# A change to a kernel

A Trainium2 kernel in raw Bass. Each change is traced through the code before it is run; then its result is given, and at the end why.

## The inputs

From the reference program:

~~~python
D_MODEL = 2048
BATCH = 1
SEQ = 512
DEPTH = 1
SB_HEADS = 16
SB_HEAD_DIM = 128
SB_WIDTH = SB_HEADS * SB_HEAD_DIM
SB_BLOCK = 128
GDN_HEADS = 16
GDN_KEY_DIM = 128
GDN_VAL_DIM = 128
GDN_QK_WIDTH = GDN_HEADS * GDN_KEY_DIM
GDN_V_WIDTH = GDN_HEADS * GDN_VAL_DIM
GDN_CONV = 4
GDN_CONV_DIM = 2 * GDN_QK_WIDTH + GDN_V_WIDTH
GDN_CHUNK = 64
IN_WIDTH = 4 * SB_WIDTH + 2 * GDN_QK_WIDTH + 2 * GDN_V_WIDTH + 2 * GDN_HEADS + 2 * D_MODEL
NORM_EPS = 1e-6
L2_EPS = 1e-6
kernel_name = "hybrid_stickbreaking_gated_deltanet_adaln"
_drawn_inputs = setup_inputs
def setup_inputs(seed: int = 0) -> dict:
    key = jax.random.key(seed)
    ks = jax.random.split(key, 16)
    f32 = jnp.float32
    x = jax.random.normal(ks[0], (BATCH, SEQ, D_MODEL), f32)
    c = jax.random.normal(ks[1], (BATCH, D_MODEL), f32)
    w_ada = jax.random.normal(ks[2], (DEPTH, D_MODEL, 3 * D_MODEL), f32) * D_MODEL ** -0.5
    b_ada = jax.random.normal(ks[3], (DEPTH, 3 * D_MODEL), f32) * 0.02
    norm_w = 1.0 + 0.02 * jax.random.normal(ks[4], (DEPTH, D_MODEL), f32)
    w_in = jax.random.normal(ks[5], (DEPTH, D_MODEL, IN_WIDTH), f32) * D_MODEL ** -0.5
    gdn_conv_w = jax.random.normal(ks[6], (DEPTH, GDN_CONV, GDN_CONV_DIM), f32) * GDN_CONV ** -0.5
    gdn_a_log = jnp.log(jax.random.uniform(ks[7], (DEPTH, GDN_HEADS), f32, 1.0, 16.0))
    dt = jnp.exp(jax.random.uniform(ks[8], (DEPTH, GDN_HEADS), f32, jnp.log(1e-3), jnp.log(1e-1)))
    gdn_dt_bias = dt + jnp.log(-jnp.expm1(-dt))
    gdn_norm_w = 1.0 + 0.02 * jax.random.normal(ks[9], (DEPTH, GDN_VAL_DIM), f32)
    w_proj_sb = jax.random.normal(ks[10], (DEPTH, SB_WIDTH, D_MODEL), f32) * SB_WIDTH ** -0.5
    w_proj_gdn = jax.random.normal(ks[11], (DEPTH, GDN_V_WIDTH, D_MODEL), f32) * GDN_V_WIDTH ** -0.5
    w_out = jax.random.normal(ks[12], (DEPTH, D_MODEL, D_MODEL), f32) * D_MODEL ** -0.5
    final_norm_w = 1.0 + 0.02 * jax.random.normal(ks[13], (D_MODEL,), f32)
    return {"x": x, "c": c, "w_ada": w_ada, "b_ada": b_ada, "norm_w": norm_w, "w_in": w_in,
            "gdn_conv_w": gdn_conv_w, "gdn_a_log": gdn_a_log, "gdn_dt_bias": gdn_dt_bias,
            "gdn_norm_w": gdn_norm_w, "w_proj_sb": w_proj_sb, "w_proj_gdn": w_proj_gdn,
            "w_out": w_out, "final_norm_w": final_norm_w}
def setup_inputs(seed=0):
    import zlib
    import numpy as np
    out = dict(_drawn_inputs(seed))
    spreads = {}
    factors = {'b_ada': 3.0, 'norm_w': 5.316, 'gdn_norm_w': 26.137, 'final_norm_w': 7.954}
    for name, (base, spread) in spreads.items():
        noise = np.random.default_rng([zlib.crc32(name.encode()), seed]).standard_normal(out[name].shape)
        drawn = base * np.exp(spread * noise) if base else spread * noise
        out[name] = __import__('jax').numpy.asarray(drawn.astype(out[name].dtype))
    for name, factor in factors.items():
        out[name] = (out[name] * factor).astype(out[name].dtype)
    return out
~~~

## The kernel

This version passes the check below. Parts that the changes do not touch are left out, as marked.

~~~python
import concourse.bass as bass
from concourse import mybir
from contextlib import ExitStack
F32 = mybir.dt.float32
F32R = mybir.dt.float32r
ACT = mybir.ActivationFunctionType
ALU = mybir.AluOpType
AXIS = mybir.AxisListType
P = 128
D = 2048
T = 512
KT = D // P
TT = T // P
HEADS = 16
HALF = KT // 2
SB_COL, GDN_COL = 0, 4 * D
BA_COL = 8 * D
# ... lines 18 to 24 left out
GDN_ORDER = (1, 0, 2, 3)
# ... lines 26 to 34 left out
class Steps:
    def __init__(self, eng, sem):
        self.eng, self.sem, self.base, self.n = eng, sem, 0, 0
    def done(self, ins):
        self.n += 1
        ins.then_inc(self.sem, 1)
        self.eng.wait_ge(self.sem, self.base + self.n)
# ... lines 42 to 44 left out
    def leave(self, rounds):
        assert self.n == self.per_round, f"{self.sem}: {self.n} steps a round"
        self.base, self.n = 0, self.kept + rounds * self.per_round
def hybrid_layer(nc, x, c, w_ada, b_ada, norm_w, w_in, conv_w, a_log, dt_bias, gdn_norm_w,
                 w_proj_sb, w_proj_gdn, w_out, final_norm_w, sb_part, gdn_gate, g_rows, out):
    ctx = ExitStack()
    with ctx:
        def sem(name):
            return ctx.enter_context(nc.semaphore(name))
        def keep(name, shape, dt=F32):
            return ctx.enter_context(nc.sbuf_tensor(name, shape, dt))
        act_hi = keep("act_hi", [P, KT, T], F32R)
        act_lo = keep("act_lo", [P, KT, T], F32R)
        w_raw = keep("w_raw", [P, 2, HALF, P])
        w_hi = keep("w_hi", [P, 2, HALF, P], F32R)
        w_lo = keep("w_lo", [P, 2, HALF, P], F32R)
        ident = keep("ident", [P, P])
        ones = keep("ones", [P, P])
# ... lines 63 to 70 left out
        cols = keep("cols", [P, 72])
        conv_cols = keep("conv_cols", [P, HEADS, 4, 3])
        stats = keep("stats", [P, HEADS, 5, TT])
        mod1 = keep("mod1", [P, KT])
        silu_c = keep("silu_c", [P, KT])
        eps_col = keep("eps_col", [P, 1])
        lnscale_col = keep("lnscale_col", [P, 1])
        zero_col = keep("zero_col", [P, 1])
        C_COL, NORM_COL, SHIFT_COL, SCALE_COL, GNORM_COL = 0, 16, 32, 48, 64
        def scope(tensors):
            with ExitStack() as s:
# ... lines 82 to 89 stand in the diff
            ("gl_tok", [P, 2, TT, HEADS], F32), ("lnb", [P, TT, HEADS], F32),
            ("gg", [P, 2, TT, HEADS], F32), ("gt_sb", [P, P], F32)])
        branch = [("branch_hi", [P, HEADS, T], F32R), ("branch_lo", [P, HEADS, T], F32R)]
        SW = T + 3 * P + 2 * P + P
        with ExitStack() as s:
            branch_hi, branch_lo = [s.enter_context(nc.sbuf_tensor(n, sh, dt)) for n, sh, dt in branch]
# ... lines 96 to 101 left out
            (y_cv, s_tmp, zt_g, kq, v_act, sq, rows, q_dec, k_dec, nkbg, v_beta, nt_l, x_ev, t_m, tt_m,
             intra, v_new, state, zg_g, nt_c, t_c, sub_n, sub_both, sub_p, hcols, hconv, hg) = scope([
                ("y_cv", [P, T], F32), ("s_tmp", [P, T], F32), ("zt_g", [P, T], F32), ("kq", [P, 2, T], F32),
                ("v_act", [P, T], F32), ("sq", [P, T], F32), ("rows", [P, 2, T], F32), ("q_dec", [P, T], F32),
# ... lines 106 to 113 left out
            (merge_in, merge_t, gate_w, gate_acc, gate_row) = scope([
                ("merge_in", [P, 2, 2, T], F32), ("merge_t", [P, T], F32), ("gate_w", [P, 2, D], F32),
                ("gate_acc", [P, D], F32), ("gate_row", [P, D], F32)])
        sub_t, sub_tt = sub_both[:, :, 0, :], sub_both[:, :, 1, :]
        x_res, fin_row, junk, ss_o, r_o = scope([
            ("x_res", [P, TT, D], F32), ("fin_row", [P, D], F32), ("junk", [P, T], F32),
            ("ss_o", [P, TT, TT], F32), ("r_o", [P, 2, TT], F32)])
        bank = [ctx.enter_context(nc.psum_tensor(f"bank{b}", [P, T], F32)) for b in range(8)]
        slab_loaded = [sem("slab_loaded0"), sem("slab_loaded1")]
        hi_ready, lo_ready, slab_used = sem("hi_ready"), sem("lo_ready"), sem("slab_used")
        unit_read = [sem("unit_read0"), sem("unit_read1")]
# ... lines 125 to 132 stand in the diff
        c_exp, x_sumsq, r_x_ready = sem("c_exp"), sem("x_sumsq"), sem("r_x_ready")
        ba_turned, ba_masked, ba_ln = sem("ba_turned"), sem("ba_masked"), sem("ba_ln")
        g_ready, g_summed, g_sum_copied, g_exps, gt_turned, gt_copied, g_rows_stored, stats_ready = [
            sem(n) for n in ("g_ready", "g_summed", "g_sum_copied", "g_exps", "gt_turned", "gt_copied",
                             "g_rows_stored", "stats_ready")]
        q_hi_ready, k_hi_ready, v_turned, v_hi_ready, v_split = [
            sem(n) for n in ("q_hi_ready", "k_hi_ready", "v_turned",
                             "v_hi_ready", "v_split")]
        scores_ready, scores_masked, sp_ln, sp_ready, sp_hi_ready, sp_split, args_ready, att_ready, att_hi_ready, att_split = [
            sem(n) for n in ("scores_ready", "scores_masked", "sp_ln", "sp_ready", "sp_hi_ready", "sp_split",
                             "args_ready", "att_ready", "att_hi_ready", "att_split")]
        av_ready, o_taken, branch_stored, z_ln, z_logsig, z_sig = [
            sem(n) for n in ("av_ready", "o_taken", "branch_stored", "z_ln", "z_logsig", "z_sig")]
        m_ln, m_sig, gate_stored = [
            sem(n) for n in ("m_ln", "m_sig", "gate_stored")]
        part_stored = [sem(f"part_stored{i}") for i in range(4)]
        mg_stored = [sem(f"mg_stored{i}") for i in range(2)]
        (silu_ln, silu_logsig, silu_sig, act_ready, squared, sumsq_ready, rnorm_ready, normed,
         rows_in, e_g, q_dec_ready, d_ready, decay_ready, gram_ready, qk_ready, intra_ready, nt_ready, nt_c_ready,
         nt_moved, sub_done, t_moved, t_ready, nt_l_ready, x_ready, x_copied, t_sum, t_new, w_ready, w_copied,
         k_turned, kdec_ready, nkbg_ready, vt_turned, vbeta_ready, hcols_ready, vnew_mm, vnew_ready, state_mm,
         state_ready, o_mm, o_squared, o_sumsq, o_rnorm, gz_ln, gz_logsig, gz_sig, g_stored) = [
            sem(n) for n in (
# ... lines 156 to 162 left out
        merge_loaded = [sem("merge_loaded0"), sem("merge_loaded1")]
        gatew_loaded = [sem("gatew_loaded0"), sem("gatew_loaded1")]
        gatew_used, y_split, gate_row_loaded, gate_summed, gate_ready, late_loaded, out_mm, out_bank_free, out_added, out_squared, out_scaled, out_stored, r_o_ready = [
            sem(n) for n in ("gatew_used", "y_split", "gate_row_loaded", "gate_summed", "gate_ready",
                             "late_loaded", "out_mm", "out_bank_free", "out_added", "out_squared", "out_scaled", "out_stored",
                             "r_o_ready")]
        decay_loaded = sem("decay_loaded")
        ss_summed, tap_ready = sem("ss_summed"), sem("tap_ready")
# ... lines 171 to 178 left out
        def _(sp_):
            def load_slab(U, half, w, col):
                s = U * 2 + half
                src = w[0, :, col:col + P] if isinstance(col, int) else w[0, :, bass.ds(sp_.snap(col), P)]
                if not (isinstance(s, int) and s < 2):
                    sp_.wait_ge(lo_ready, s - 1)
                sp_.dma_start(w_raw[:, half, :, :],
                              src[half * HALF * P:(half + 1) * HALF * P, :].rearrange("(k p) n -> p k n", p=P)
                              ).then_inc(slab_loaded[half], 16)
            sp_.wait_ge(stage_cleared, 2)
            for row, src in ((C_COL, c[0, :]), (NORM_COL, norm_w[0, :]),
                             (SHIFT_COL, b_ada[0, 0:D]), (SCALE_COL, b_ada[0, D:2 * D])):
                sp_.dma_start(row_stage[row:row + KT, :], src.rearrange("(k p) -> k p", p=P)).then_inc(rows_loaded, 16)
            sp_.dma_start(row_stage[GNORM_COL:GNORM_COL + 1, :], gdn_norm_w).then_inc(rows_loaded, 16)
            for pair in range(2):
                sp_.dma_start(conv_stage[0:96, pair, :],
                              conv_w[0, 2 * pair:2 * pair + 2, :].rearrange("j (u p) -> (j u) p", p=P)
                              ).then_inc(rows_loaded, 16)
            sp_.dma_start(al_row[:, :], a_log.broadcast_to([P, HEADS])).then_inc(decay_loaded, 16)
# ... lines 198 to 211 stand in the diff
                        load_slab(U + m, half, w_in, h * P + (col + order[m] * D))
                        after(2 * m + half)
            def nothing(_):
                pass
            def store_g_rows():
# ... lines 217 to 224 left out
            def sb_merge(grp):
                for i in range(4):
                    for half in range(2):
                        load_slab(grp * 8 + (U_SBOUT + i), half, w_in, grp * (4 * P) + (MSB_COL + i * P))
                    if i == 1 and not (isinstance(grp, int) and grp == 0):
                        store_part(grp - 1, 3)
                for i in range(4):
                    for half in range(2):
                        load_slab(grp * 8 + (U_SBOUT + 4 + i), half, w_proj_sb, (grp * 4 + i) * P)
# ... lines 234 to 290 left out
            def merge_unit(n, odd, first):
                for half in range(2):
                    load_slab(n + U_GDNOUT, half, w_proj_gdn, n * P)
                if first and n == 0:
# ... lines 295 to 301 left out
                    sp_.dma_start(gate_row[:, :], b_ada[0:1, 2 * D:3 * D].broadcast_to([P, D])).then_inc(gate_row_loaded, 16)
# ... lines 303 to 308 left out
                sp_.dma_start(gate_w[:, odd, :], w_ada[0, bass.ds(n * P, P), 2 * D:3 * D]).then_inc(gatew_loaded[odd], 16)
# ... lines 310 to 314 left out
            def out_slabs(nb, late):
                for j in range(8):
                    s = nb * 8 + (2 * U_OUT + j)
                    sp_.wait_ge(lo_ready, s - 1)
# ... lines 319 to 321 left out
                    if late and j == 3:
                        sp_.wait_ge(slab_used, 2 * U_OUT)
                        for t in range(TT):
                            sp_.dma_start(x_res[:, t, :], x[0, t * P:(t + 1) * P, :]).then_inc(late_loaded, 16)
                        sp_.dma_start(fin_row[:, :], final_norm_w.rearrange("(a d) -> a d", a=1).broadcast_to([P, D])).then_inc(late_loaded, 16)
# ... lines 327 to 334 left out
        def _(pool):
# ... lines 336 to 340 left out
            g.memset(row_stage[:, :], 0.0).then_inc(stage_cleared, 1)
            g.memset(conv_stage[:, :, :], 0.0).then_inc(stage_cleared, 1)
# ... lines 343 to 373 left out
            def product(out_, a, b, done, count):
                g.tensor_tensor(out_, a, b, ALU.mult).then_inc(done, 1)
                pool.wait_ge(done, count)
            def silu_product(i, m, dst):
                pool.wait_ge(silu_sig, i * 3 + (m + 1))
                product(dst, y_cv[:, :], s_tmp[:, :], act_ready, i * 3 + (m + 1))
# ... lines 380 to 382 left out
            def gdn(i, proj, mid):
                h = i - 1
                def level_product(level):
                    product(nt_l[:, :, :], rows[:, 1, :].rearrange("p (c n) -> p c n", c=TT),
# ... lines 387 to 392 stand in the diff
                    pool.wait_ge(t_moved, h * (16 * TT) + 16 * TT)
                    for kind, dst in ((0, t_m), (1, tt_m)):
                        product(dst[:, :, :].rearrange("p c (b i) -> p c b i", b=NSUB),
                                t_c[:, :, kind, :].unsqueeze(2).broadcast_to([P, TT, NSUB, SUB]),
# ... lines 397 to 401 left out
                if proj:
                    for m in range(2):
                        silu_product(i, m, kq[:, m, :])
                        normalise(i, m)
                    pool.wait_ge(e_g, i + 1)
# ... lines 407 to 415 stand in the diff
            gdn(HEADS, False, True)
        @block.tensor
        def _(pe):
            mm = nc.tensor.matmul
            def unit(U, ubase, i, rounds, mv_hi, mv_lo, side=None):
                b, count = read_count(ubase, i, rounds)
                reads = count - 1
                for k in range(KT):
                    half = k // HALF
                    if k % HALF == 0:
# ... lines 426 to 433 stand in the diff
                    last = mm(bank[b][:, :], lo, mv_hi[:, k, :], start=False, stop=k == KT - 1)
                    if k % HALF == HALF - 1:
                        last.then_inc(slab_used, 1)
                    if side is not None:
                        side(16 * (i % 4) + k)
            pe.wait_ge(consts_made, 1)
            pe.wait_ge(rows_loaded, 16 * 7)
# ... lines 441 to 446 stand in the diff
                    pe.wait_ge(x_t_ready, k - 3)
# ... lines 448 to 462 stand in the diff
                    for t in range(TT):
                        last = nc.tensor.transpose(bank[2][:, t * P:(t + 1) * P], ba_t[:, t * P:(t + 1) * P], ident[:, :])
                    last.then_inc(ba_turned, 1)
                if pos == 20:
                    pe.wait_ge(g_ready, 1)
                    mm(bank[3][:, 0:TT * HEADS], gt_sb[:, :], g_tok[:, :, :].rearrange("p c h -> p (c h)"), start=True, stop=True)
                    mm(bank[3][:, TT * HEADS:2 * TT * HEADS], ones[:, :], g_tok[:, :, :].rearrange("p c h -> p (c h)"),
                       start=False, stop=True, skip_group_check=True).then_inc(g_summed, 1)
                if pos == 30:
# ... lines 472 to 474 left out
            def sb_side(g):
                def side(pos):
                    if pos in (2, 4, 6):
                        if pos == 2:
# ... lines 479 to 481 left out
                            if not (isinstance(g, int) and g == 0):
# ... lines 483 to 500 left out
                    if pos == 30:
                        pe.wait_ge(sp_split, g * 3 + 3)
                        for b in range(TT):
                            for b2 in range(TT - 1, b - 1, -1):
# ... lines 505 to 507 left out
                                for src in (sp_hi, sp_lo):
                                    last = mm(dst, lhs[:, :], src[:, SP_AT[b2]:SP_AT[b2] + n], start=False, stop=True,
                                              skip_group_check=True)
                            if b != 2:
                                last.then_inc(args_ready, 1)
                    if pos == 48:
# ... lines 514 to 517 left out
                        for b in range(TT):
                            at = slice(SP_AT[b], SP_AT[b] + T - b * P)
                            dst = bank[6][:, b * P:T]
                            mm(dst, v_hi[:, b, :], sp_hi[:, at], start=b == 0, stop=False, skip_group_check=True)
                            mm(dst, v_hi[:, b, :], sp_lo[:, at], start=False, stop=False, skip_group_check=True)
                            last = mm(dst, v_lo[:, b, :], sp_hi[:, at], start=False, stop=b == 3, skip_group_check=True)
                        last.then_inc(av_ready, 1)
                return side
            for i in range(4):
                unit(U_SB + i, U_SB, i, 0, act_hi, act_lo, decay_tables)
            with nc.tensor.Fori(1, HEADS) as h:
                for i in range(4):
                    unit(h * 4 + (U_SB + i), U_SB, i, h * 2, act_hi, act_lo, sb_side(h - 1))
            def sb_merge(grp, side):
                for i in range(8):
                    mv = (act_hi, act_lo) if i < 4 else (branch_hi, branch_lo)
                    if i == 4:
                        pe.wait_ge(branch_stored, HEADS)
                    unit(grp * 8 + (U_SBOUT + i), U_SBOUT, i, grp * 4, *mv, side if i < 4 else None)
            sb_merge(0, sb_side(HEADS - 1))
            with nc.tensor.Fori(1, 4) as grp:
                sb_merge(grp, None)
            def gdn_side(i, proj, mid):
                g = i - 1
# ... lines 542 to 548 stand in the diff
                            last.then_inc(vt_turned, 1)
                        for level, (x_pos, t_pos) in enumerate(((11, 14), (17, 20), (23, 26))):
                            if pos == x_pos:
                                pe.wait_ge(nt_l_ready, g * 3 + (level + 1))
                                if level:
# ... lines 554 to 557 left out
                                for t in range(TT):
                                    last = mm(bank[4][:, tok[t]], nt_l[:, t, :], t_m[:, t, :], start=t == 0, stop=True,
                                              skip_group_check=True)
                                last.then_inc(x_ready, 1)
                            if pos == t_pos:
# ... lines 563 to 567 left out
                                if level < 2:
                                    for t in range(TT):
                                        last = mm(bank[5][:, tok[t]], tt_m[:, t, :], x_ev[:, t, :], start=t == 0, stop=True,
                                                  skip_group_check=True)
                                    last.then_inc(t_sum, 1)
                                for t in range(TT):
                                    last = mm(bank[6][:, tok[t]], x_ev[:, t, :], tt_m[:, t, :], start=t == 0, stop=True,
                                              skip_group_check=True)
                                last.then_inc(t_sum, 1)
                        if pos == 29:
                            pe.wait_ge(t_new, g * 5 + 5)
                            pe.wait_ge(nkbg_ready, g + 1)
                            for t in range(1, TT):
                                last = mm(bank[4][:, tok[t]], nkbg[:, t, :], tt_m[:, t, :], start=t == 1, stop=True,
                                          skip_group_check=True)
                            last.then_inc(w_ready, 1)
                        for t in range(TT):
                            if pos == 29 + 5 * t:
# ... lines 586 to 595 left out
                                if t:
                                    if t == 1:
                                        pe.wait_ge(q_dec_ready, g + 1)
                                    mm(bank[7][:, tok[t]], state[:, t % 2, :], q_dec[:, tok[t]], start=False, stop=False,
                                       skip_group_check=True)
                            if pos == 32 + 5 * t:
# ... lines 602 to 604 left out
                                if t < TT - 1:
                                    mm(bank[3][:, P:2 * P], k_dec[:, t, :], v_new[:, :], start=True, stop=True).then_inc(state_mm, 1)
                                last = mm(bank[7][:, tok[t]], v_new[:, :], intra[:, t, :], start=t == 0, stop=True,
                                          skip_group_check=True)
                                if t == TT - 1:
                                    last.then_inc(o_mm, 1)
                        if pos == 53:
# ... lines 612 to 614 left out
                            mm(bank[2][:, :], ones[:, :], sq[:, :], start=True, stop=True).then_inc(o_sumsq, 1)
                    if proj:
                        for m, p in ((0, 30), (1, 46)):
                            if pos == p:
# ... lines 619 to 621 left out
                                mm(bank[2][:, :], ones[:, :], sq[:, :], start=True, stop=True).then_inc(sumsq_ready, 1)
                        if pos == 38:
                            pe.wait_ge(normed, i * 2 + 1)
                            for t in range(TT):
                                last = mm(bank[4][:, tok[t]], kq[:, 0, tok[t]], kq[:, 0, tok[t]], start=t == 0, stop=True,
                                          skip_group_check=True)
                            last.then_inc(gram_ready, 1)
                        if pos == 54:
                            pe.wait_ge(normed, i * 2 + 2)
                            for t in range(TT):
                                last = mm(bank[6][:, tok[t]], kq[:, 0, tok[t]], kq[:, 1, tok[t]], start=t == 0, stop=True,
                                          skip_group_check=True)
# ... lines 634 to 658 left out
            with nc.tensor.Fori(0, 2) as pair:
                for odd in range(2):
                    for j in range(8):
                        pe.wait_ge(lo_ready, pair * 16 + (2 * U_OUT + 8 * odd + j + 1))
                        hi = w_hi[:, j % 2, :, :].rearrange("p a b -> p (a b)")
                        lo = w_lo[:, j % 2, :, :].rearrange("p a b -> p (a b)")
# ... lines 665 to 677 left out
                        last.then_inc(slab_used, 1)
        @block.scalar
        def _(act):
            steps = Steps(act, act_step)
            a = nc.scalar.activation
            def signal(ins, done, count):
                ins.then_inc(done, 1)
                act.wait_ge(done, count)
            def split_hi(U, half):
                act.wait_ge(slab_loaded[half], U * 16 + 16)
                if not (isinstance(U, int) and U == 0):
                    act.wait_ge(slab_used, U * 2 + (half - 1))
                a(w_hi[:, half, :, :], w_raw[:, half, :, :], ACT.Copy).then_inc(hi_ready, 1)
            def unit_done(U):
                act.wait_ge(slab_used, U * 2 + 2)
# ... lines 693 to 701 left out
            act.wait_ge(cols_ready, 1)
# ... lines 703 to 711 left out
            for k in range(KT):
                act.wait_ge(x_turned, k + 1)
                a(x_t[:, k, :], bank[4 + k % 4][:, :], ACT.Copy).then_inc(x_t_ready, 1)
            for half in range(2):
                split_hi(0, half)
            for k in range(KT):
                act.wait_ge(h_ready, k + 1)
                a(act_hi[:, k, :], x_t[:, k, :], ACT.Copy).then_inc(h_hi_done, 1)
# ... lines 720 to 731 left out
            def sb_round(U, g, after, evac):
                for j in range(8):
                    split_hi(U + j // 2, j % 2)
                    if g is not None:
# ... lines 736 to 745 left out
                        if j == 2:
                            act.wait_ge(v_turned, g + 1)
                            a(v_hi[:, :, :].rearrange("p c d -> p (c d)"), bank[5][:, :], ACT.Copy).then_inc(v_hi_ready, 1)
                            for n, (lo, hi) in enumerate(SP_BANK):
                                act.wait_ge(sp_ready, g * 3 + (n + 1))
                                a(sp_hi[:, lo:hi], sp[:, lo:hi], ACT.Copy).then_inc(sp_hi_ready, 1)
                    evac(j)
                    if g is not None and j == 5:
                        for n, (lo, hi) in enumerate(SP_BANK):
                            act.wait_ge(args_ready, g * 3 + (n + 1))
                            signal(a(sp[:, lo:hi], score_bank[n], ACT.Exp), att_ready, g * 3 + (n + 1))
                            a(sp_hi[:, lo:hi], sp[:, lo:hi], ACT.Copy).then_inc(att_hi_ready, 1)
# ... lines 758 to 760 left out
            def take_qkv(h):
                def evac(j):
                    for i, dst, done in ((0, q_hi, q_hi_ready), (1, k_hi, k_hi_ready)):
                        if j == 2 * i + 3:
# ... lines 765 to 768 left out
                            a(dst[:, :], bank[b][:, :], ACT.Copy, scale=SCALE if i == 0 else 1.0).then_inc(done, 1)
# ... lines 770 to 805 left out
            def gdn_round(U, i, proj, mid, evac):
# ... lines 807 to 815 left out
                def silu(m):
                    b, count = read_count(U_GDN, m, i * 2)
                    act.wait_ge(unit_read[b], count)
                    softplus_tail(y_cv[:, :], s_tmp[:, :], silu_ln, i * 3 + (m + 1))
                def sig(m):
                    act.wait_ge(silu_logsig, i * 3 + (m + 1))
                    signal(a(s_tmp[:, :], s_tmp[:, :], ACT.Exp), silu_sig, i * 3 + (m + 1))
# ... lines 823 to 827 left out
                def rnorm(m):
                    act.wait_ge(sumsq_ready, i * 2 + (m + 1))
                    steps.done(a(sq[:, :], bank[2][:, :], ACT.Ln, bias=eps_col[:, :]))
                    signal(a(sq[:, :], sq[:, :], ACT.Exp, scale=-0.5, bias=(lnscale_col if m == 1 else zero_col)[:, :]),
# ... lines 832 to 836 left out
                    act.wait_ge(w_ready, g + 1)
                    signal(a(x_ev[:, 1:TT, :].rearrange("p c n -> p (c n)"), bank[4][:, P:T], ACT.Copy), w_copied, g + 1)
                def vnew(t):
                    act.wait_ge(vnew_mm, g * 4 + (t + 1))
                    signal(a(v_new[:, :], bank[3][:, 0:P], ACT.Copy), vnew_ready, g * 4 + (t + 1))
# ... lines 842 to 847 stand in the diff
                    if mid and j == 1:
                        act.wait_ge(gz_logsig, g + 1)
                        signal(a(zt_g[:, :], zt_g[:, :], ACT.Exp), gz_sig, g + 1)
                    if mid and j == 2:
                        x_copy(0)
                    if j == 3:
                        if proj:
                            tap(0)
                        if mid:
                            x_copy(1)
                        if proj:
                            silu(0)
                        if mid:
                            x_copy(2)
                    if j == 4:
                        if proj:
                            sig(0)
                            act.wait_ge(rows_in, i * 32 + 32)
                            if mid:
                                act.wait_ge(unit_read[read_count(U_GDN, 3, 0)[0]], read_count(U_GDN, 3, g * 2)[1])
                            signal(a(zt_g[:, :], rows[:, 0, :], ACT.Exp), e_g, i + 1)
# ... lines 869 to 874 left out
                    if j == 5:
# ... lines 876 to 884 left out
                        if mid:
                            vnew(2)
                        if proj:
                            sig(1)
                            square(1)
                    if j == 6:
                        if mid:
                            vnew(3)
                        if proj:
                            rnorm(1)
                    if j == 7:
                        if proj:
                            tap(2)
                        if mid:
                            act.wait_ge(o_mm, g + 1)
                            if proj:
                                act.wait_ge(normed, i * 2 + 2)
                            signal(a(sq[:, :], bank[7][:, :], ACT.Square), o_squared, g + 1)
                        if proj:
                            silu(2)
                        if mid:
# ... lines 906 to 913 stand in the diff
                steps.enter(i, 1, 11)
                gdn_round(i * 4 + U_GDN, i, True, True, nothing)
                steps.leave(HEADS - 1)
            def gdn_gate_unit(grp, i):
                if isinstance(grp, int) and grp == 0 and i < 2:
# ... lines 919 to 938 left out
            for nb in range(TT):
                for j in range(2 if nb == 0 else 0, 8):
                    s = 2 * U_OUT + 8 * nb + j
                    act.wait_ge(slab_loaded[j % 2], (s // 2 + 1) * 16)
                    act.wait_ge(slab_used, s - 1)
                    a(w_hi[:, j % 2, :, :], w_raw[:, j % 2, :, :], ACT.Copy).then_inc(hi_ready, 1)
# ... lines 945 to 954 left out
            steps.done(a(r_o[:, 0, :], r_o[:, 0, :], ACT.Ln, scale=1.0 / D, bias=eps_col[:, :]))
            signal(a(r_o[:, 1, :], r_o[:, 0, :], ACT.Exp, scale=-0.5), r_o_ready, 1)
        @block.vector
        def _(dve):
            steps = Steps(dve, dve_step)
            v = nc.vector
            def signal(ins, done, count):
                ins.then_inc(done, 1)
                dve.wait_ge(done, count)
            def split_lo(U, half):
                dve.wait_ge(hi_ready, U * 2 + (half + 1))
                v.tensor_tensor(w_lo[:, half, :, :], w_raw[:, half, :, :], w_hi[:, half, :, :].bitcast(F32), ALU.subtract
                                ).then_inc(lo_ready, 1)
            dve.wait_ge(cols_turned, 1)
            for pair in range(2):
                src = bank[0][:, (pair + 1) * P:(pair + 1) * P + 96].rearrange("p (j m h) -> p h j m", j=2, m=3)
                for j in range(2):
                    steps.done(v.tensor_copy(conv_cols[:, :, 2 * pair + j, :], src[:, :, j, :]))
            signal(v.tensor_copy(cols[:, :], bank[0][:, 0:72]), cols_ready, 1)
# ... lines 974 to 1008 stand in the diff
                    dve.wait_ge(slab_used, 2)
                    signal(v.tensor_copy(ba_t[:, :], bank[0][:, :]), unit_read[0], 1)
                if j == 2:
                    dve.wait_ge(decay_loaded, 32)
                    dve.wait_ge(ba_turned, 1)
                    src = bank[2][:, :].rearrange("p (c n) -> p c n", c=TT)
                    signal(v.tensor_copy(ba_w[:, :, 0:HEADS], src[:, :, 0:HEADS]), ba_masked, 1)
                    signal(v.tensor_tensor(ba_w[:, :, HEADS:2 * HEADS], src[:, :, HEADS:2 * HEADS],
                                           dt_row[:, :].unsqueeze(1).broadcast_to([P, TT, HEADS]), ALU.add), ba_masked, 2)
                    dve.wait_ge(ba_ln, 1)
                    steps.done(v.scalar_tensor_tensor(lnb[:, :, :], ba_w[:, :, 0:HEADS], 0.0, ba_l[:, :, 0:HEADS],
                                                      ALU.min, ALU.subtract))
                    steps.done(v.scalar_tensor_tensor(g_tok[:, :, :], ba_w[:, :, HEADS:2 * HEADS], 0.0,
                                                      ba_l[:, :, HEADS:2 * HEADS], ALU.max, ALU.add))
                    signal(v.scalar_tensor_tensor(g_tok[:, :, :], g_tok[:, :, :], -1.0,
                                                  al_row[:, :].unsqueeze(1).broadcast_to([P, TT, HEADS]), ALU.mult, ALU.mult),
                           g_ready, 1)
                if j == 4:
# ... lines 1027 to 1029 left out
                    signal(v.tensor_tensor(gg[:, 1, :, :], gg[:, 0, :, :], lnb[:, :, :], ALU.add), g_sum_copied, 2)
# ... lines 1031 to 1040 left out
            def store_branch(src, h, done, count):
                hi = branch_hi[:, bass.ds(h, 1), :].rearrange("p a t -> p (a t)")
                lo = branch_lo[:, bass.ds(h, 1), :].rearrange("p a t -> p (a t)")
# ... lines 1044 to 1107 left out
            def sb_merge(grp, g):
                def gate(i):
                    merge_logsig(U_SBOUT, i, grp * 4, gate4[:, i, :], grp * 4 + i)
                def product(i):
                    b, count = read_count(U_SBOUT, 4 + i, grp * 4)
                    dve.wait_ge(m_sig, grp * 4 + (i + 1))
                    dve.wait_ge(slab_used, grp * 16 + (2 * (U_SBOUT + 4 + i) + 2))
# ... lines 1115 to 1123 left out
            def last_product(grp):
                b, count = read_count(U_SBOUT, 7, grp * 4)
                dve.wait_ge(m_sig, grp * 4 + 4)
                dve.wait_ge(slab_used, grp * 16 + (2 * (U_SBOUT + 7) + 2))
                signal(v.tensor_tensor(gate4[:, 3, :], bank[b][:, :], gate4[:, 3, :], ALU.mult), unit_read[b], count)
            sb_merge(0, HEADS - 1)
            with v.Fori(1, 4) as grp:
                for j in range(16):
# ... lines 1132 to 1137 left out
                    if j in (11, 13, 15):
# ... lines 1139 to 1141 left out
                        dve.wait_ge(slab_used, grp * 16 + (2 * (U_SBOUT + 4 + i) + 2))
                        signal(v.tensor_tensor(gate4[:, i, :], bank[b][:, :], gate4[:, i, :], ALU.mult), unit_read[b], count)
            def gdn_round(U, i, proj, mid, evac):
# ... lines 1145 to 1147 left out
                def conv(m):
                    b, count = read_count(U_GDN, m, i * 2)
                    dve.wait_ge(tap_ready, i * 3 + (m + 1))
                    for back in (1, 2, 3):
                        ins = v.scalar_tensor_tensor(y_cv[:, back:T], bank[b][:, 0:T - back], hconv[:, 3 - back, GDN_ORDER[m]:GDN_ORDER[m] + 1],
# ... lines 1153 to 1168 left out
                def new_state(t):
                    dve.wait_ge(state_mm, g * 3 + (t + 1))
                    dst, src = state[:, (t + 1) % 2, :], bank[3][:, P:2 * P]
                    if t == 0:
                        ins = v.tensor_copy(dst, src)
                    else:
                        ins = v.scalar_tensor_tensor(dst, state[:, t % 2, :], hcols[:, 4, t:t + 1], src, ALU.mult, ALU.add)
                    signal(ins, state_ready, g * 3 + (t + 1))
                def substitute(n, first, end):
# ... lines 1178 to 1180 left out
                    for r in range(first, end):
# ... lines 1182 to 1184 left out
                        ins = v.tensor_reduce(sub_t[:, r, 0:r], prod, axis=AXIS.X, op=ALU.add)
# ... lines 1186 to 1190 left out
                def decays():
                    dve.wait_ge(e_g, i + 1)
                    for kind, mask in ((0, causal_neg), (1, strict_neg)):
                        for t in range(TT):
                            ins = v.scalar_tensor_tensor(rows[:, kind, tok[t]], rows[:, kind, tok[t]], hg[:, t:t + 1],
# ... lines 1196 to 1313 left out
            def merge(n, m, odd):
                b, count = read_count(U_GDNOUT, odd, m)
                dve.wait_ge(merge_loaded[odd], m * 32 + 32)
                dve.wait_ge(slab_used, m * 4 + (2 * (U_GDNOUT + odd) + 2))
                signal(v.tensor_tensor(merge_t[:, :], bank[b][:, :], merge_in[:, odd, 1, :], ALU.mult), unit_read[b], count)
                steps.done(v.tensor_tensor(merge_t[:, :], merge_t[:, :], merge_in[:, odd, 0, :], ALU.add))
                hi = act_hi[:, bass.ds(n, 1), :].rearrange("p a t -> p (a t)")
                lo = act_lo[:, bass.ds(n, 1), :].rearrange("p a t -> p (a t)")
# ... lines 1322 to 1340 left out
            for n in range(TT):
                ins = v.tensor_tensor(gate_row[:, n * T:(n + 1) * T], bank[4 + n][:, :], gate_row[:, n * T:(n + 1) * T], ALU.add)
                if n < TT - 1:
                    steps.done(ins)
                else:
                    ins.then_inc(out_bank_free, 8)
                    dve.wait_ge(out_bank_free, 8)
            dve.wait_ge(late_loaded, 16 * (TT + 1))
            def out_split(nb, j):
                s = nb * 8 + (2 * U_OUT + j)
                dve.wait_ge(hi_ready, s + 1)
                v.tensor_tensor(w_lo[:, j % 2, :, :], w_raw[:, j % 2, :, :], w_hi[:, j % 2, :, :].bitcast(F32), ALU.subtract
                                ).then_inc(lo_ready, 1)
            def add_block(nb, pair, odd):
                for t in range(TT):
                    if t < TT - 1:
                        dve.wait_ge(out_mm, nb * 3 + (t + 1))
                    else:
                        dve.wait_ge(slab_used, nb * 8 + (2 * U_OUT + 8))
# ... lines 1360 to 1392 left out
~~~

## The check

Each version is built for the chip and then run in the instruction-level simulator with its race detector on. The run must end, and the outputs must be finite and agree with the reference within bounds. A version can fail by a data race, a semaphore race, a deadlock, NaN or inf, wrong values, a read of memory that it has not written, or a refusal by the build. The simulator fills memory that was never written with NaN and refuses most reads of bytes that still belong to an earlier tile.

## Change 1, to the kernel above

~~~diff
--- before.py
+++ after.py
@@ -82,8 +82,8 @@
                 return [s.enter_context(nc.sbuf_tensor(n, shape, dt)) for n, shape, dt in tensors]
         (x_sb, x_t, ada_acc, ada_w, row_stage, conv_stage, al_row, dt_row, ss_x, r_x, ba_t, ba_w, ba_l,
          g_tok, gl_tok, lnb, gg, gt_sb) = scope([
-            ("x_sb", [P, TT, D], F32), ("x_t", [P, KT, T], F32), ("ada_acc", [P, 2 * D], F32),
-            ("ada_w", [P, 2, D], F32), ("row_stage", [P, P], F32), ("conv_stage", [P, 2, P], F32),
+            ("x_sb", [P, TT, D], F32), ("x_t", [P, KT, T], F32), ("ada_acc", [P, 2, T], F32),
+            ("ada_w", [P, 4, 4, T], F32), ("row_stage", [P, P], F32), ("conv_stage", [P, 2, P], F32),
             ("al_row", [P, HEADS], F32), ("dt_row", [P, HEADS], F32), ("ss_x", [P, TT], F32),
             ("r_x", [P, TT], F32), ("ba_t", [P, T], F32), ("ba_w", [P, TT, 2 * HEADS], F32),
             ("ba_l", [P, TT, 2 * HEADS], F32), ("g_tok", [P, TT, HEADS], F32),
@@ -125,8 +125,9 @@
         act_step, dve_step, pool_step = sem("act_step"), sem("dve_step"), sem("pool_step")
         consts_made, consts_cast = sem("consts_made"), sem("consts_cast")
         stage_cleared, rows_loaded, x_loaded = sem("stage_cleared"), sem("rows_loaded"), sem("x_loaded")
-        wada_loaded = [sem("wada_loaded0"), sem("wada_loaded1")]
-        wada_used = sem("wada_used")
+        wada_loaded = [sem(f"wada_loaded{i}") for i in range(4)]
+        shift_used, scale_used = sem("shift_used"), sem("scale_used")
+        silu_c_ready = sem("silu_c_ready")
         cols_turned, cols_ready, x_normed = sem("cols_turned"), sem("cols_ready"), sem("x_normed")
         x_turned, x_t_ready, ada_summed = sem("x_turned"), sem("x_t_ready"), sem("ada_summed")
         h_ready, h_hi_done, h_split = sem("h_ready"), sem("h_hi_done"), sem("h_split")
@@ -198,14 +199,18 @@
             sp_.dma_start(dt_row[:, :], dt_bias.broadcast_to([P, HEADS])).then_inc(decay_loaded, 16)
             for t in range(TT):
                 sp_.dma_start(x_sb[:, t, :], x[0, t * P:(t + 1) * P, :]).then_inc(x_loaded, 16)
-            for n in range(2 * KT):
-                k, part = n // 2, n % 2
-                if n >= 2:
-                    sp_.wait_ge(wada_used, n - 1)
-                sp_.dma_start(ada_w[:, part, :], w_ada[0, k * P:(k + 1) * P, part * D:(part + 1) * D]
-                              ).then_inc(wada_loaded[part], 16)
-            for half in range(2):
-                load_slab(0, half, w_in, BA_COL)
+            for m in range(KT):
+                cb, kb = m // 4, m % 4
+                for part, used in ((0, shift_used), (1, scale_used)):
+                    if m >= 2:
+                        sp_.wait_ge(used, m - 1)
+                    slot = m % 2 * 2 + part
+                    sp_.dma_start(ada_w[:, slot, :, :],
+                                  w_ada[0, kb * 4 * P:(kb + 1) * 4 * P, part * D + cb * T:part * D + (cb + 1) * T
+                                        ].rearrange("(k p) n -> p k n", p=P)).then_inc(wada_loaded[slot], 16)
+                if m == 3:
+                    for half in range(2):
+                        load_slab(0, half, w_in, BA_COL)
             def head_units(U, col, order, h, after):
                 for m in range(4):
                     for half in range(2):
@@ -387,6 +392,7 @@
                             level_mask[:, level:level + 1, :].broadcast_to([P, TT, P]),
                             nt_l_ready, h * 3 + (level + 1))
                 if mid:
+                    silu_product(h, 2, v_act[:, :])
                     pool.wait_ge(nt_ready, h + 1)
                     pool.wait_ge(qk_ready, h + 1)
                     level_product(0)
@@ -407,9 +413,6 @@
                     if mid:
                         pool.wait_ge(o_mm, h + 1)
                     product(q_dec[:, :], kq[:, 1, :], zt_g[:, :], q_dec_ready, i + 1)
-                    if mid:
-                        pool.wait_ge(vt_turned, h + 1)
-                    silu_product(i, 2, v_act[:, :])
             gdn(0, True, False)
             with g.Fori(1, HEADS) as i:
                 gdn(i, True, True)
@@ -426,8 +429,6 @@
                         pe.wait_ge(lo_ready, U * 2 + (half + 1))
                     if k == 0 and not (isinstance(reads, int) and reads <= 0):
                         pe.wait_ge(unit_read[b], reads)
-                    if isinstance(U, int) and U == 0:
-                        pe.wait_ge(h_split, k + 1)
                     hi, lo = w_hi[:, half, k % HALF, :], w_lo[:, half, k % HALF, :]
                     mm(bank[b][:, :], hi, mv_hi[:, k, :], start=k == 0, stop=False)
                     mm(bank[b][:, :], hi, mv_lo[:, k, :], start=False, stop=False)
@@ -441,6 +442,37 @@
             nc.tensor.transpose(bank[0][:, 0:P], row_stage[:, :], ident[:, :])
             nc.tensor.transpose(bank[0][:, P:2 * P], conv_stage[:, 0, :], ident[:, :])
             nc.tensor.transpose(bank[0][:, 2 * P:3 * P], conv_stage[:, 1, :], ident[:, :]).then_inc(cols_turned, 1)
+            def scale_columns(cb):
+                for kb in range(4):
+                    m = 4 * cb + kb
+                    pe.wait_ge(wada_loaded[m % 2 * 2 + 1], 16 * (m // 2 + 1))
+                    for kk in range(4):
+                        k = 4 * kb + kk
+                        for jj in range(4):
+                            last = mm(bank[2 + cb % 2][:, jj:jj + 1], ada_w[:, m % 2 * 2 + 1, kk, jj * P:(jj + 1) * P], silu_c[:, k:k + 1],
+                                      start=k == 0 and jj == 0, stop=k == KT - 1, skip_group_check=True)
+                    last.then_inc(scale_used, 1)
+            def shift_columns(cb):
+                pe.wait_ge(shift_used, 4 * cb + 4)
+                for jj in range(4):
+                    last = mm(bank[2 + cb % 2][:, 4 + jj:5 + jj], ada_acc[:, cb % 2, jj * P:(jj + 1) * P], ones[:, 0:1],
+                              start=False, stop=True, skip_group_check=True)
+                last.then_inc(ada_summed, 1)
+            def first_unit(cb):
+                for k in range(4 * cb, 4 * cb + 4):
+                    half = k // HALF
+                    if k % HALF == 0:
+                        pe.wait_ge(lo_ready, half + 1)
+                    pe.wait_ge(h_split, k + 1)
+                    hi, lo = w_hi[:, half, k % HALF, :], w_lo[:, half, k % HALF, :]
+                    mm(bank[0][:, :], hi, act_hi[:, k, :], start=k == 0, stop=False)
+                    mm(bank[0][:, :], hi, act_lo[:, k, :], start=False, stop=False)
+                    last = mm(bank[0][:, :], lo, act_hi[:, k, :], start=False, stop=k == KT - 1)
+                    if k % HALF == HALF - 1:
+                        last.then_inc(slab_used, 1)
+            pe.wait_ge(silu_c_ready, 1)
+            pe.wait_ge(cols_ready, 1)
+            scale_columns(0)
             pe.wait_ge(x_normed, TT)
             for k in range(KT):
                 if k >= 4:
@@ -448,15 +480,13 @@
                 for t in range(TT):
                     last = nc.tensor.transpose(bank[4 + k % 4][:, t * P:(t + 1) * P], x_sb[:, t, k * P:(k + 1) * P], ident[:, :])
                 last.then_inc(x_turned, 1)
-            for part in range(2):
-                pe.wait_ge(wada_used, 2 * KT - 1 + part)
-                for k in range(KT):
-                    j = part * KT + k
-                    last = mm(bank[1][:, j:j + 1], ada_acc[:, j * P:(j + 1) * P], ones[:, 0:1],
-                              start=j == 0, stop=True, skip_group_check=True)
-            last.then_inc(ada_summed, 1)
+            shift_columns(0)
+            for cb in range(1, 4):
+                scale_columns(cb)
+                shift_columns(cb)
+                first_unit(cb - 1)
             pe.wait_ge(consts_cast, 2)
-            unit(0, 0, 0, 0, act_hi, act_lo)
+            first_unit(3)
             def decay_tables(pos):
                 if pos == 4:
                     pe.wait_ge(unit_read[0], 1)
@@ -542,7 +572,7 @@
                 tok = [slice(t * P, (t + 1) * P) for t in range(TT)]
                 def side(pos):
                     if mid:
-                        if pos == 3:
+                        if pos == 8:
                             pe.wait_ge(act_ready, g * 3 + 3)
                             for t in range(TT):
                                 last = nc.tensor.transpose(bank[5][:, tok[t]], v_act[:, tok[t]], ident[:, :])
@@ -842,6 +872,8 @@
                 for j in range(8):
                     split_hi(U + j // 2, j % 2)
                     if mid and j == 0:
+                        act.wait_ge(silu_logsig, g * 3 + 3)
+                        signal(a(s_tmp[:, :], s_tmp[:, :], ACT.Exp), silu_sig, g * 3 + 3)
                         unit_done(g * 4 + (U_GDN + 3))
                         act.wait_ge(q_dec_ready, g + 1)
                         softplus_tail(bank[read_count(U_GDN, 3, 0)[0]][:, :], zt_g[:, :], gz_ln, g + 1)
@@ -906,8 +938,6 @@
                             act.wait_ge(o_sumsq, g + 1)
                             steps.done(a(sq[:, :], bank[2][:, :], ACT.Ln, scale=1.0 / P, bias=eps_col[:, :]))
                             signal(a(sq[:, :], sq[:, :], ACT.Exp, scale=-0.5), o_rnorm, g + 1)
-                        if proj:
-                            sig(2)
                     evac(j)
             gdn_round(U_GDN, 0, True, False, nothing)
             with nc.scalar.Fori(1, HEADS) as i:
@@ -974,35 +1004,51 @@
             dve.wait_ge(c_exp, 1)
             steps.done(v.tensor_scalar(silu_c[:, :], silu_c[:, :], 1.0, None, ALU.add))
             steps.done(v.reciprocal(silu_c[:, :], silu_c[:, :]))
-            steps.done(v.tensor_tensor(silu_c[:, :], silu_c[:, :], cols[:, C_COL:C_COL + KT], ALU.mult))
+            signal(v.tensor_tensor(silu_c[:, :], silu_c[:, :], cols[:, C_COL:C_COL + KT], ALU.mult), silu_c_ready, 1)
             dve.wait_ge(r_x_ready, 1)
             for t in range(TT):
                 signal(v.tensor_scalar(x_sb[:, t, :], x_sb[:, t, :], r_x[:, t:t + 1], None, ALU.mult), x_normed, t + 1)
-            for n in range(2 * KT):
-                k, part = n // 2, n % 2
-                acc = ada_acc[:, part * D:(part + 1) * D]
-                dve.wait_ge(wada_loaded[part], 16 * (k + 1))
-                if k == 0:
-                    ins = v.tensor_scalar(acc, ada_w[:, part, :], silu_c[:, 0:1], None, ALU.mult)
-                else:
-                    ins = v.scalar_tensor_tensor(acc, ada_w[:, part, :], silu_c[:, k:k + 1], acc, ALU.mult, ALU.add)
-                signal(ins, wada_used, n + 1)
-            for half in range(2):
-                split_lo(0, half)
-            dve.wait_ge(ada_summed, 1)
-            steps.done(v.tensor_tensor(cols[:, SHIFT_COL:SHIFT_COL + 2 * KT], bank[1][:, 0:2 * KT],
-                                       cols[:, SHIFT_COL:SHIFT_COL + 2 * KT], ALU.add))
-            steps.done(v.scalar_tensor_tensor(mod1[:, :], cols[:, SCALE_COL:SCALE_COL + KT], 1.0,
-                                              cols[:, NORM_COL:NORM_COL + KT], ALU.add, ALU.mult))
-            for k in range(KT + 1):
-                if k < KT:
-                    dve.wait_ge(x_t_ready, k + 1)
-                    v.tensor_scalar(x_t[:, k, :], x_t[:, k, :], mod1[:, k:k + 1], cols[:, SHIFT_COL + k:SHIFT_COL + k + 1],
-                                    ALU.mult, ALU.add).then_inc(h_ready, 1)
-                if k:
-                    dve.wait_ge(h_hi_done, k)
-                    v.tensor_tensor(act_lo[:, k - 1, :], x_t[:, k - 1, :], act_hi[:, k - 1, :].bitcast(F32), ALU.subtract
-                                    ).then_inc(h_split, 1)
+            def shift_products(m):
+                cb, kb = m // 4, m % 4
+                acc = ada_acc[:, cb % 2, :]
+                dve.wait_ge(wada_loaded[m % 2 * 2], 16 * (m // 2 + 1))
+                for kk in range(4):
+                    k = 4 * kb + kk
+                    src = ada_w[:, m % 2 * 2, kk, :]
+                    if k == 0:
+                        ins = v.tensor_scalar(acc, src, silu_c[:, 0:1], None, ALU.mult)
+                    else:
+                        ins = v.scalar_tensor_tensor(acc, src, silu_c[:, k:k + 1], acc, ALU.mult, ALU.add)
+                    if kk < 3:
+                        steps.done(ins)
+                    else:
+                        signal(ins, shift_used, m + 1)
+            def modulate(cb):
+                dve.wait_ge(ada_summed, cb + 1)
+                four = slice(4 * cb, 4 * cb + 4)
+                shift = cols[:, SHIFT_COL + 4 * cb:SHIFT_COL + 4 * cb + 4]
+                scale = cols[:, SCALE_COL + 4 * cb:SCALE_COL + 4 * cb + 4]
+                steps.done(v.tensor_tensor(shift, bank[2 + cb % 2][:, 4:8], shift, ALU.add))
+                steps.done(v.tensor_tensor(scale, bank[2 + cb % 2][:, 0:4], scale, ALU.add))
+                steps.done(v.scalar_tensor_tensor(mod1[:, four], scale, 1.0, cols[:, NORM_COL + 4 * cb:NORM_COL + 4 * cb + 4],
+                                                  ALU.add, ALU.mult))
+                for k in range(4 * cb, 4 * cb + 5):
+                    if k < 4 * cb + 4:
+                        dve.wait_ge(x_t_ready, k + 1)
+                        v.tensor_scalar(x_t[:, k, :], x_t[:, k, :], mod1[:, k:k + 1], cols[:, SHIFT_COL + k:SHIFT_COL + k + 1],
+                                        ALU.mult, ALU.add).then_inc(h_ready, 1)
+                    if k > 4 * cb:
+                        dve.wait_ge(h_hi_done, k)
+                        v.tensor_tensor(act_lo[:, k - 1, :], x_t[:, k - 1, :], act_hi[:, k - 1, :].bitcast(F32), ALU.subtract
+                                        ).then_inc(h_split, 1)
+            for m in range(KT):
+                shift_products(m)
+                if m == 4:
+                    for half in range(2):
+                        split_lo(0, half)
+                if m % 4 == 1 and m > 4:
+                    modulate(m // 4 - 1)
+            modulate(3)
             def decay_tables(j):
                 nb = TT * HEADS
                 if j == 1:
~~~

### Trace

1. Hunks in order.
- `ada_acc` becomes [P,2,T] and `ada_w` becomes [P,4,4,T].
- Semaphores: four `wada_loaded`, `shift_used`, `scale_used` and `silu_c_ready` replace two `wada_loaded` and `wada_used` (four more in all).
- SP streams 512x512 blocks of `w_ada`, and slab 0 loads after m=3.
- Pool: `silu_product(.., 2, v_act)` moves from the end of a round to the start of the next round's mid part, and its `vt_turned` wait goes.
- PE: `unit` loses the `h_split` wait. `scale_columns`, `shift_columns` and `first_unit` are new, on banks 2, 3 and 0. The `v_act` transposes move from pos 3 to pos 8.
- ACT: `sig(2)` moves from j=7 to the next round's j=0.
- DVE: `shift_products` and `modulate` work per block of four columns.

2. Space. `ada_acc` shrinks 12 KiB and `ada_w` grows 16 KiB. The first scope is 65536 + 4096 + 32768 = 102400 bytes, plus 6816 for the small tensors: 109216. The branch pair (65536) with the merge scope (43008) is 108544, if they nest as the indentation suggests. That would put the peak at most 672 bytes above one that already fits. The kept tensors of lines 63 to 70 are hidden, so the full total cannot be formed. Tensors after `ada_w` move up 4 KiB. Which SB tensors then share bytes with `ba_t` or `gt_sb` rests on lines 96 to 101, also hidden.

3. `ada_w` slots. For m, slot = m%2*2+part. m=0 uses 0,1; m=1 uses 2,3; m=2 reuses 0,1 after `shift_used`>=1 and `scale_used`>=1; m=15 waits for 14, which covers m=13. Shift slots are read by DVE alone and scale slots by PE alone, each behind `wada_loaded[slot]` >= 16*(m//2+1). A second DMA on one slot semaphore is issued only after the reader has met the earlier count, so no two fills mix. The Trainium skill warns about sharing a semaphore between in-flight DMAs; this arrangement avoids that.

4. Shapes. The source is 512 rows by 512 columns, seen as p,k,n = 128,4,512; the slot is [P,4,T]. Row kb*512+kk*128+p matches `silu_c[:, 4*kb+kk]`. The matmul takes an fp32 [128,128] stationary and an fp32 [128,1] moving operand, giving column jj of the bank, which is modulation column 4*cb+jj. `modulate` adds `bank[..][:, 0:4]` to scale and `4:8` to shift, agreeing with the two writers.

5. Does the start flag destroy a partial sum? In bank 2, only k=0, jj=0 has start. It clears the bank's bits; jj=1..3 at k=0 then overwrite, and later k accumulate. Columns 4 to 7 come with start=False onto clear bits and overwrite. Columns are disjoint and no second start comes before the next block.

6. Bank reuse. `scale_columns(2)` writes bank 2 again. Just before it, PE ran `first_unit(0)`, whose `pe.wait_ge(h_split, k + 1)` reaches 4; DVE raises that only after `modulate(0)` read bank 2 under `steps.done`. Block 3 on bank 3 is covered by `h_split` 8. Neighbouring blocks are on different banks. Bank 0 held the column transposes; `cols_ready` is waited for before `first_unit`. Decay tables enter bank 2 after `unit_read[0]`, which DVE raises after `modulate(3)`. Whether hidden ACT lines 703 to 711 touch bank 2 or 3 cannot be seen.

7. `ada_acc` ring. m=8 rewrites half 0. DVE ran `modulate(0)` at m=5, behind `ada_summed`>=1, so the PE read is over. m=12 rewrites half 1 after `modulate(1)` at m=9. Each accumulation step waits on itself through `steps.done` or `signal`.

8. Can the prologue hang? PE `scale_columns(0)` needs m=0..3 loads; SP m=2 needs `shift_used` 1, from DVE, which needs no PE product beyond `cols_turned`. After m=4 DVE waits for `hi_ready`; ACT splits slab 0 after the x transposes, which PE issues after `scale_columns(0)`, and slab 0 was requested at m=3. At m=5 `modulate(0)` needs `shift_columns(0)`, which needs `shift_used` 4: met. Middle trip: `shift_columns(1)` needs 8, reached after `modulate(0)`; `first_unit(0)` needs `h_split` 4: met. SP m=6 needs `scale_used` 5, given early in `scale_columns(1)`. Last: `shift_columns(3)` needs 16, after `modulate(2)`, which needs `ada_summed` 3; `first_unit(3)` follows `modulate(3)`. No cycle.

9. Unit 0's bookkeeping. `first_unit` raises `slab_used` at k=7 and k=15, total 2, as `dve.wait_ge(slab_used, 2)` expects. Units from U_SB need no `h_split`, since PE has met 16 by then.

10. Pool's removed `vt_turned`. Is `v_act` overwritten while PE still transposes the older head? Pool writes `v_act` for h at the start of round h+1. In round h it met `pool.wait_ge(o_mm, ...)`, raised at pos 47, while that round's transposes stood at pos 8. That wait stays, so the write is ordered. Head 0 has no earlier reader; the final `gdn(HEADS, False, True)` still has its product.

11. `sig(2)`. At j=0 of round g+1 ACT waits for `silu_logsig` g*3+3. Formerly ACT waited for it inside round g, so DVE can produce it without the next round's splits. The last round has mid true, so head 15 is served. `sig` uses `signal`, so the step count of 11 is unchanged.

12. `y_cv` and `s_tmp` now live into the next round. The next rewriters are `tap(0)` and `silu(0)` at ACT j=3. `tap`'s waits are in left-out lines. The counter it would naturally wait on, `act_ready`, keeps its numbering; the printed lines do not decide it.

13. PE pos 8. It follows the wait for `lo_ready` U*2+2, whereas pos 3 needed only U*2+1. If DVE waited for `vt_turned` before its second `split_lo` of the round, PE and DVE would block each other. That place in DVE lies in left-out lines and nothing printed puts it there. On the visible side the chain is ACT j=0, Pool product, PE pos 8, all acyclic: Pool's `q_dec` precedes the product, so ACT's `q_dec_ready` wait at j=0 is met. Bank 5 is next written at pos 14, still after pos 8.

14. Weighing. No printed line yields a fault. The riskiest new access is the `v_act` write without `vt_turned`, closed by the `o_mm` wait. The remaining doubt is a hang around pos 8 or a missing `act_ready` wait at `tap(0)`, both out of sight. The forecast is a pass.

Verdict before the run: it passes the check (chance of passing: 71 in 100).

### Result

The version passed the check.

## Why change 1 passed

A near version failed with a data race:

~~~text
PsumBankConflict: PSUM bank conflict (core 0): DVE READ(bank2) and the earlier PE WRITE(bank2) both use PSUM bank 2, partitions 0-31, and nothing orders them: the earlier instruction is PE instruction #165 and engine DVE is only synchronized with PE instructions through #135.
Prior Instruction I-1347 :  PE Matmult out=[dt.float32@bank2_set+5:[[512, 128], [1, 1]]] in=[dt.float32@silu_c_set+7:[[16, 128], [1, 1]], dt.float32@ada_w_set+7808:[[8192, 128], [1, 128]]] start_tensor_calc=False stop_tensor_calc=False tile_size=(128, 128) tile_position=(0, 0) 
[cut]
~~~

From that version to this one:

~~~diff
--- before.py
+++ after.py
@@ -450,14 +450,12 @@
                         k = 4 * kb + kk
                         for jj in range(4):
-                            j = 4 * cb + jj
-                            last = mm(bank[2][:, j:j + 1], ada_w[:, m % 2 * 2 + 1, kk, jj * P:(jj + 1) * P], silu_c[:, k:k + 1],
-                                      start=cb == 0 and k == 0 and jj == 0, stop=k == KT - 1, skip_group_check=True)
+                            last = mm(bank[2 + cb % 2][:, jj:jj + 1], ada_w[:, m % 2 * 2 + 1, kk, jj * P:(jj + 1) * P], silu_c[:, k:k + 1],
+                                      start=k == 0 and jj == 0, stop=k == KT - 1, skip_group_check=True)
                     last.then_inc(scale_used, 1)
             def shift_columns(cb):
                 pe.wait_ge(shift_used, 4 * cb + 4)
                 for jj in range(4):
-                    j = 4 * cb + jj
-                    last = mm(bank[1][:, j:j + 1], ada_acc[:, cb % 2, jj * P:(jj + 1) * P], ones[:, 0:1],
-                              start=j == 0, stop=True, skip_group_check=True)
+                    last = mm(bank[2 + cb % 2][:, 4 + jj:5 + jj], ada_acc[:, cb % 2, jj * P:(jj + 1) * P], ones[:, 0:1],
+                              start=False, stop=True, skip_group_check=True)
                 last.then_inc(ada_summed, 1)
             def first_unit(cb):
@@ -1031,6 +1029,6 @@
                 shift = cols[:, SHIFT_COL + 4 * cb:SHIFT_COL + 4 * cb + 4]
                 scale = cols[:, SCALE_COL + 4 * cb:SCALE_COL + 4 * cb + 4]
-                steps.done(v.tensor_tensor(shift, bank[1][:, four], shift, ALU.add))
-                steps.done(v.tensor_tensor(scale, bank[2][:, four], scale, ALU.add))
+                steps.done(v.tensor_tensor(shift, bank[2 + cb % 2][:, 4:8], shift, ALU.add))
+                steps.done(v.tensor_tensor(scale, bank[2 + cb % 2][:, 0:4], scale, ALU.add))
                 steps.done(v.scalar_tensor_tensor(mod1[:, four], scale, 1.0, cols[:, NORM_COL + 4 * cb:NORM_COL + 4 * cb + 4],
                                                   ALU.add, ALU.mult))
~~~

The weakest place is `modulate(cb)` reading PSUM while PE runs on to `scale_columns(cb + 1)`, which waits for loaded weights, not for DVE. The line that keeps it right is `last = mm(bank[2 + cb % 2][:, jj:jj + 1], ...)`, with the matching reads `bank[2 + cb % 2][:, 4:8]` and `[:, 0:4]`: the block being read and the block being summed use different banks.

A bank returns two blocks later. `scale_columns(2)` follows `first_unit(0)`, whose `pe.wait_ge(h_split, k + 1)` reaches 4, and DVE raises that only after its reads of bank 2. `scale_columns(3)` follows `h_split` 8 in the same way.

The near version kept all scale sums in `bank[2][:, j:j + 1]`. Its message names the write at `bank2_set+5`, with `silu_c_set+7` and `ada_w_set+7808`. That is cb=1, jj=1, k=7, m=5, slot 3: 3*2048 + 3*512 + 128 = 7808. PE instruction #135 is the last of `shift_columns(0)` (3 + 64 + 64 + 4), whose `ada_summed` DVE waited for, so the DVE read is that of `modulate(0)`.

The columns were disjoint. The rule, from the Trainium skill's PSUM page and the message, goes by bank and quadrant. Bank 1 in that version was safe, because `shift_columns(1)` waits for `shift_used` 8, which DVE raises after `modulate(0)`.

The trace in hindsight. The forecast was right. Step 6 decided it: "Neighbouring blocks are on different banks", with `h_split` 4 and 8 for the reuse; step 5 adds the start flags. Step 14 ranked the `v_act` write as riskiest, and its `o_mm` closure holds; the near run shows the bank choice was the finer margin.

The pass settles, for the checker, the doubts left to unseen lines: the space and overlay total in step 2, banks 2 and 3 in step 6, `tap(0)` in step 12, and the DVE order around pos 8 in step 13. It settles nothing about the chip.

To carry over. When one engine's phase is split into blocks that another engine reads between them, check per PSUM bank and quadrant, not per column, that the next block's writes either use another bank or quadrant or are ordered after that read, as here by a wait for a count that the reader raises after its read.
